# A change to a kernel

A Trainium2 kernel in raw Bass for eight cores. Each change is traced through the code before it is run; then its result is given, and at the end why.

## The inputs

From the reference program:

~~~python
D_MODEL = 1024
BATCH = 8
SEQ = 2048
DEPTH = 1
GRID_W = 64
CTX_LEN = 256
D_POOL = 1024
POOL_GROUPS = 4
POOL_WINDOWS = (2, 4, 8, 16)
POOL_GW = D_POOL // POOL_GROUPS
D_LRU = 1024
LRU_BLOCKS = 8
LRU_BW = D_LRU // LRU_BLOCKS
LRU_CONV_W = 4
LRU_C = 8.0
D_FF = 3 * D_MODEL
FFN_CONV_W = 3
N_MOD = 6
EPS = 1e-6
D_IN = D_POOL + 2 * D_LRU + 2 * D_MODEL
SPLITS = (D_POOL, D_POOL + D_LRU, D_POOL + 2 * D_LRU, D_POOL + 2 * D_LRU + D_MODEL)
def setup_inputs(seed: int = 0) -> dict:
    key = jax.random.key(seed)
    ks = jax.random.split(key, 32)
    f32 = jnp.float32
    def nrm(k, shape, scale):
        return jax.random.normal(k, shape, f32) * scale
    p_lam = jax.random.uniform(ks[19], (DEPTH, 2, D_LRU), f32, 0.9, 0.999)
    return {
        'x': nrm(ks[0], (BATCH, SEQ, D_MODEL), 1.0),
        'c': nrm(ks[1], (BATCH, D_MODEL), 1.0),
        'ctx': nrm(ks[2], (BATCH, CTX_LEN, D_MODEL), 1.0),
        'c_ctx': nrm(ks[3], (D_MODEL,), 1.0),
        'w_mod': nrm(ks[4], (DEPTH, D_MODEL, N_MOD * D_MODEL), D_MODEL ** -0.5),
        'b_mod': nrm(ks[5], (DEPTH, N_MOD * D_MODEL), 0.01),
        'g_pre_mix': 1.0 + nrm(ks[6], (DEPTH, D_MODEL), 0.05),
        'g_post_mix': 1.0 + nrm(ks[7], (DEPTH, D_MODEL), 0.05),
        'g_pre_ffn': 1.0 + nrm(ks[8], (DEPTH, D_MODEL), 0.05),
        'g_post_ffn': 1.0 + nrm(ks[9], (DEPTH, D_MODEL), 0.05),
        'w_in': nrm(ks[10], (DEPTH, D_MODEL, D_IN), D_MODEL ** -0.5),
        'pool_w': nrm(ks[11], (DEPTH, POOL_GROUPS, POOL_GW, POOL_GW), POOL_GW ** -0.5),
        'pool_scale': 1.0 + nrm(ks[12], (DEPTH, D_POOL), 0.1),
        'lru_conv_w': nrm(ks[13], (DEPTH, LRU_CONV_W, D_LRU), LRU_CONV_W ** -0.5),
        'lru_conv_b': nrm(ks[14], (DEPTH, D_LRU), 0.01),
        'lru_wa': nrm(ks[15], (DEPTH, 2, LRU_BLOCKS, LRU_BW, LRU_BW), LRU_BW ** -0.5),
        'lru_ba': nrm(ks[16], (DEPTH, 2, D_LRU), 0.01),
        'lru_wx': nrm(ks[17], (DEPTH, 2, LRU_BLOCKS, LRU_BW, LRU_BW), LRU_BW ** -0.5),
        'lru_bx': nrm(ks[18], (DEPTH, 2, D_LRU), 0.01),
        'lru_lambda': jnp.log(p_lam) - jnp.log1p(-p_lam),
        'w_proj_pool': nrm(ks[20], (DEPTH, D_POOL, D_MODEL), D_POOL ** -0.5),
        'w_proj_lru': nrm(ks[21], (DEPTH, D_LRU, D_MODEL), D_LRU ** -0.5),
        'w_out': nrm(ks[22], (DEPTH, D_MODEL, D_MODEL), D_MODEL ** -0.5),
        'w_up': nrm(ks[23], (DEPTH, D_MODEL, 2 * D_FF), D_MODEL ** -0.5),
        'ffn_conv_w': nrm(ks[24], (DEPTH, FFN_CONV_W, FFN_CONV_W, 1, D_FF), 1.0 / FFN_CONV_W),
        'ffn_conv_b': nrm(ks[25], (DEPTH, D_FF), 0.01),
        'w_down': nrm(ks[26], (DEPTH, D_FF, D_MODEL), D_FF ** -0.5),
    }
~~~

## The kernel

This version passes the check below. Parts that the changes do not touch are left out, as marked.

~~~python
import numpy as np
from contextlib import ExitStack
import concourse.bass as bass
import concourse.mybir as mybir
from concourse.bass_utils import run_bass_kernel_spmd
F32 = mybir.dt.float32
BF16 = mybir.dt.bfloat16
AF = mybir.ActivationFunctionType
ALU = mybir.AluOpType
NCORES = 8
D = 1024
T = 2048
CT = 256
TT = T + CT
EPS = 1e-6
KB = 1024
AW = 53200
POOL_WINDOWS = (2, 4, 8, 16)
SEGS = [(0, 256)] + [(256 + 512 * i, 512) for i in range(4)]
_VEC_SPEC = [("g_pre_mix", 8), ("g_post_mix", 8), ("g_pre_ffn", 8), ("g_post_ffn", 8), ("pool_scale", 8),
             ("lru_conv_w", 32), ("lru_conv_b", 8), ("lru_ba", 16), ("lru_bx", 16), ("lru_lambda", 16),
             ("ffn_conv_w", 216), ("ffn_conv_b", 24), ("b_mod", 48)]
VOFF = {}
# ... lines 24 to 27 left out
NV = _o
class Count:
    def __init__(self, sem, keys, step=1):
        self.sem, self.step, self.n = sem, step, 0
        self.at = {k: step * (i + 1) for i, k in enumerate(keys)}
        assert len(self.at) == len(keys)
    def __getitem__(self, key):
        return self.sem, self.at[key]
    def tick(self, key):
        self.n += self.step
        assert self.at[key] == self.n, (key, self.at[key], self.n)
        return self.sem, self.step
    @property
    def last(self):
        return self.sem, self.step * len(self.at)
class Carve:
    def __init__(self, arena, base, size):
        self.arena, self.end, self.cur = arena, base + size, base
    def _take(self, nbytes):
        off = self.cur
        self.cur = (off + nbytes + 63) // 64 * 64
        assert off % 4 == 0 and self.cur <= self.end, ("carve overflow", self.cur, self.end)
        return off
    def f(self, n):
        off = self._take(4 * n)
        return self.arena[:, off // 4: off // 4 + n]
    def b(self, n):
        off = self._take(2 * n)
        return self.arena[:, off // 4: off // 4 + n // 2].bitcast(BF16)
def build_program():
    nc = bass.Bass("TRN2", target_bir_lowering=False)
    def din(name, shape):
        return nc.dram_tensor(name, shape, F32, kind="ExternalInput").ap()
# ... lines 61 to 75 left out
    outT = nc.dram_tensor("outT", [D, T], F32, kind="ExternalOutput").ap()
    wupS = nc.dram_tensor("wupS", [24, 128, 2048], BF16, kind="Internal").ap()
    wdnS = nc.dram_tensor("wdnS", [8, 128, 3072], BF16, kind="Internal").ap()
    woutS = nc.dram_tensor("woutS", [8, 128, 1024], BF16, kind="Internal").ap()
    es = ExitStack()
    with es:
        arena = es.enter_context(nc.sbuf_tensor("arena", [128, AW], F32))
        ps = [es.enter_context(nc.psum_tensor("ps%d" % i, [128, 512], F32)) for i in range(8)]
        def count(name, keys, step=1):
            return Count(es.enter_context(nc.semaphore(name)), list(keys), step)
        def rows(ap, c):
            return ap.rearrange("p (r c) -> p r c", c=c)
        R_H = (0, 36 * KB)
        R_Y = (36 * KB, 64 * KB)
        R_S = (100 * KB, 84 * KB)
        R_W = (184 * KB, AW * 4 - 184 * KB)
# ... lines 92 to 102 left out
        W_DYN = (cw.cur, R_W[0] + R_W[1] - cw.cur)
        def V(name, i=0, n=1):
            o = VOFF[name] + i
            return vecs[:, o:o + n]
# ... lines 107 to 110 left out
        def MOD(which, c, r=0):
            return mod3[:, which * 8 + c, r:r + 1]
# ... lines 113 to 121 left out
        sdb = cy.f(512)
        xa3 = [rows(xa[si], SEGS[si][1]) for si in range(5)]
        xT3 = xT.rearrange("(c p) t -> p c t", p=128)
        cT3 = ctxT.rearrange("(c p) t -> p c t", p=128)
        oT3 = outT.rearrange("(c p) t -> p c t", p=128)
        h3 = rows(Carve(arena, *R_H).b(8 * TT), TT)
        cy = Carve(arena, *R_Y)
        ypool3 = rows(cy.b(8 * T), T)
        ylru3 = rows(cy.b(8 * T), T)
        cwd = Carve(arena, *W_DYN)
        lruw = cwd.b(4096)
        poolw = cwd.b(2048)
        winb = [cwd.b(1024) for _ in range(3)]
        cs = Carve(arena, *R_S)
        cnt3 = rows(cs.f(T), 64)
        PQ = [[cs.f(47 * 79), cs.f(47 * 79)] for _ in range(2)]
        dbf = [cs.b(T), cs.b(T)]
        cs = Carve(arena, *R_S)
        LOFF = 264
        upad = cs.b(2320)
        dgw = cs.b(32 * 128)
        m2b = cs.f(TT)
        xcb = m2b[:, 0:TT // 2].bitcast(BF16)
        xc = cs.f(TT)
        m2 = [cs.f(TT), m2b]
        ra = [cs.f(TT), cs.f(TT)]
        ib = [cs.f(TT), cs.f(TT)]
        gel = cs.f(T)
        cs = Carve(arena, *R_S)
        m3 = rows(cs.b(8 * T), T)
        S_C2 = cs.cur
        sgb = [[cs.f(512), cs.f(512)] for _ in range(2)]
        t12 = [[cs.f(512), cs.f(512)] for _ in range(2)]
        cwd = Carve(arena, *W_DYN)
        c1w = [[cwd.b(1024) for _ in range(4)] for _ in range(2)]
        cs = Carve(arena, S_C2, R_S[0] + R_S[1] - S_C2)
        sq2 = [cs.f(640), cs.f(640)]
        tm2 = [cs.f(640), cs.f(640)]
        sd2 = cs.f(640)
        rstd2 = cs.f(640)
        gpad = [cs.f(660) for _ in range(4)]
        mixB = cs.f(8 * 640)
        ssum2 = cs.f(640)
        prod = [cs.f(512)]
        cb = Carve(arena, 0, R_H[1] + R_Y[1])
        xt13 = rows(cb.f(8 * 640), 640)
        mixA = cb.f(8 * 640)
        hf3 = rows(cb.b(8 * 640), 640)
        a3 = rows(cb.b(24 * 512), 512)
        wupb = [cb.b(2048) for _ in range(3)]
        wdnb = [cb.b(3072) for _ in range(2)]
        prod.append(cb.f(512))
        mix3s = [rows(m, 640) for m in (mixA, mixB)]
        f3s = [rows(m[:, 0:8 * 512], 512) for m in (mixA, mixB)]
        gp3s = [rows(g, 66) for g in gpad]
        cwd = Carve(arena, *W_DYN)
        accb = [cwd.f(512) for _ in range(4)]
        acc3s = [rows(a, 64) for a in accb]
        wupb.append(cwd.b(2048))
        woutb = [cwd.b(1024) for _ in range(3)]
        XLOAD = {1: 0, 2: 1, 4: 2, 6: 3, 8: 4}
        XSTAT = {3: 0, 5: 1, 7: 2, 9: 3, 11: 4}
        G, N8, R4, R5, R2 = range(4), range(8), range(4), range(5), range(2)
        PASSES = [[1 << i for i in range(w.bit_length() - 1)] for w in POOL_WINDOWS]
        def by_pool(j):
            return j % 4 == 3
        def geom(tl):
            r0, r1 = max(8 * tl - 1, 0), min(8 * tl + 9, 32)
            ntok = (r1 - r0) * 64
            return r0, ntok, [(0, 512), (512, ntok - 512)]
        def pool_views(g, cl):
            w = POOL_WINDOWS[g]
            n = (32 + w - 1) * (64 + w - 1)
            return [rows(PQ[cl][i][:, 0:n], 64 + w - 1) for i in R2]
        def zero_borders(g, cl):
            w = POOL_WINDOWS[g]
            hw, Hp, Wp = w // 2, 32 + w - 1, 64 + w - 1
            Pv, Qv = pool_views(g, cl)
            out = [Pv[:, 0:hw, :], Pv[:, hw:hw + 32, 0:hw]]
            if hw > 1:
                out += [Pv[:, hw + 32:Hp, :], Pv[:, hw:hw + 32, hw + 64:Wp]]
            if w in (2, 8):
                out.append(Qv[:, 0:hw, 0:64])
                if hw > 1:
                    out.append(Qv[:, hw + 32:Hp, 0:64])
            return out
        win_order = [("u", 2 * g + cl) for g in G for cl in R2] + [("zu", 0)]
        for n in N8:
            win_order += [("zg", n)] + ([("zu", n + 1)] if n < 7 else [])
        win_at = {k: i for i, k in enumerate(win_order)}
        win_row = {k: (k[1] if k[0] == "u" else 8 + k[1] if k[0] == "zu" else 16 + k[1]) for k in win_order}
        d_vecs, d_ident, d_cc, d_cn1 = [count(n, [0], 16) for n in ("d_vecs", "d_ident", "d_cc", "d_cn1")]
        d_wmod = [count("d_wmod%d" % i, range(i, 12, 2), 16) for i in R2]
        d_x = [count("d_x%d" % i, [0], 16) for i in R5]
        d_lruw, d_poolw = count("d_lruw", R2, 16), count("d_poolw", [0], 16)
        d_win = [count("d_win%d" % i, win_order[i::3], 16) for i in range(3)]
        d_cast = count("d_cast", range(48), 16)
        d_c1w = [[count("d_c1w%d%d" % (s, i), range(s, 8, 2), 16) for i in R4] for s in R2]
        wo_keys = [(tl, oc) for tl in R4 for oc in N8]
        wup_keys = [(tl, j) for tl in R4 for j in range(24)]
        d_wo = [count("d_wo%d" % i, wo_keys[i::3], 16) for i in range(3)]
        d_wup = [count("d_wup%d" % i, wup_keys[i::4], 16) for i in range(4)]
        d_wdn = [count("d_wdn%d" % i, wo_keys[i::2], 16) for i in R2]
        d_xt = [count("d_xt%d" % c, R4, 16) for c in N8]
        d_out = count("d_out", R4, 16)
        pe_done = es.enter_context(nc.semaphore("pe_done"))
        s_ssil, s_modfm = count("s_ssil", [0]), count("s_modfm", [0])
        s_modrow = count("s_modrow", range(12))
# ... lines 230 to 235 left out
        s_upad = count("s_upad", [(n, si) for n in N8 for si in R5])
        s_xc = count("s_xc", [(n, si) for n in N8 for si in R5])
        gate_keys = [(n, d, k, si) for n in N8 for d in R2 for k in R2 for si in R5]
        s_gate = count("s_gate", gate_keys)
        s_decay = count("s_decay", [(n, d, i) for n in N8 for d in R2 for i in range(3)])
        s_gel = count("s_gel", [(n, t) for n in N8 for t in R4])
        s_sig = count("s_sig", [(oc, t, i) for oc in N8 for t in R4 for i in R2])
        s_mix = count("s_mix", [(tl, oc, s) for tl in R4 for oc in N8 for s in R2])
        s_sq = count("s_sq", [(tl, w, c) for tl in R4 for w in range(3) for c in N8])
        s_ln = count("s_ln", [(tl, w, s) for tl in R4 for w in range(3) for s in ((0, 1) if w < 2 else (0,))])
        s_rs = count("s_rs", [(tl, w) for tl in R4 for w in range(3)])
        s_hf = count("s_hf", [(tl, c) for tl in R4 for c in N8])
        s_gp = count("s_gp", [(tl, j, s) for tl in R4 for j in range(24) for s in R2])
        s_tap0 = count("s_tap0", wup_keys)
        s_gelu = count("s_gelu", wup_keys)
        s_f = count("s_f", wo_keys)
        s_addA = count("s_addA", [(si, c) for si in R5 for c in range(1, 8)])
        s_xn = count("s_xn", [(si, c) for si in R5 for c in N8])
        s_der = count("s_der", ["b0", "b1", "A1", "A1c", "GG1", "A2", "GG2", "hs1", "hb"])
        s_cn1, s_cnt = count("s_cn1", [0]), count("s_cnt", G)
        pass_keys = [(g, i, cl) for g in G for i in range(2 * len(PASSES[g])) for cl in R2]
        s_pass = count("s_pass", pass_keys)
        s_avg = count("s_avg", [(g, cl) for g in G for cl in R2])
        s_dev = count("s_dev", [(g, cl, t) for g in G for cl in R2 for t in R4])
        s_dgw = count("s_dgw", range(32))
        s_xcb = count("s_xcb", N8)
        s_b = count("s_b", [(n, d, i) for n in N8 for d in R2 for i in R2])
        s_scan = count("s_scan", [(n, d) for n in N8 for d in range(3)])
        s_ylru = count("s_ylru", [(n, i) for n in N8 for i in R2])
        s_m = count("s_m", [(oc, t, i) for oc in N8 for t in R4 for i in range(3)])
        s_add = count("s_add", [(tl, w, c) for tl in R4 for w in range(3) for c in range(1, 8)])
        s_x1 = count("s_x1", [(tl, c, i) for tl in R4 for c in N8 for i in R2])
        s_tn = count("s_tn", [(tl, c) for tl in R4 for c in N8])
        s_tap = count("s_tap", [(tl, p, tap, i) for tl in R4 for p in range(12) for tap in range(1, 9) for i in R2 if not by_pool(2 * p + i)])
        s_a = count("s_a", wup_keys)
        s_o = count("s_o", [(tl, oc, i) for tl in R4 for oc in N8 for i in R2])
        s_ones = count("s_ones", [0])
        s_zero = count("s_zero", [(g, cl, i) for g in G for cl in R2 for i in range(len(zero_borders(g, cl)))])
        s_upz = count("s_upz", [0])
        s_gpz = count("s_gpz", [(k, q) for k in R2 for q in R4])
        s_prod = count("s_prod", [(tl, j, tap) for tl in R4 for j in range(24) if by_pool(j) for tap in range(1, 9)])
        s_ptap = count("s_ptap", [(tl, j, tap) for tl in R4 for j in range(24) if by_pool(j) for tap in range(1, 9)])
        def conv_done(tl, j):
            return s_ptap[tl, j, 8] if by_pool(j) else s_tap[tl, j // 2, 8, j % 2]
        def gate_read(tl, j):
            return s_prod[tl, j, 8] if by_pool(j) else s_tap[tl, j // 2, 8, j % 2]
        def zero_last(g, cl):
            return s_zero[g, cl, len(zero_borders(g, cl)) - 1]
        full, bank = {}, {}
        freed = [None] * 8
        def take(key, by):
            full[key] = len(full) + 1
            bank[key] = b = (len(full) - 1) % 8
            before, freed[b] = freed[b], by
            return ps[b], before
        def pe(e):
            def proj(wt, si, b, n):
                o = SEGS[si][0]
                for k in N8:
                    i = e.matmul(b[:, 0:n], wt[:, k * 128:(k + 1) * 128], h3[:, k, o:o + n], start=k == 0, stop=k == 7)
                i.then_inc(pe_done, 1)
            def stat(key, by, src, n):
                b, before = take(key, by)
                e.wait_ge(*before)
                e.matmul(b[:, 0:n], ones, src, start=True, stop=True).then_inc(pe_done, 1)
            e.wait_ge(*s_ssil[0])
            e.wait_ge(*s_ones[0])
            for blk in range(12):
                b, before = take(("mod", blk), s_modrow[blk])
                e.wait_ge(*d_wmod[blk % 2][blk])
                if before:
                    e.wait_ge(*before)
                for k in N8:
                    i = e.matmul(b[0:2, :], s3[:, k, :], wmb[blk % 2][:, k * 512:(k + 1) * 512], start=k == 0, stop=k == 7)
                i.then_inc(pe_done, 1)
                if blk in XSTAT:
                    si = XSTAT[blk]
                    n = SEGS[si][1]
                    b, before = take(("statA", si), s_rsA[si, 0])
                    if before:
                        e.wait_ge(*before)
                    e.wait_ge(*s_addA[si, 7])
                    e.matmul(b[:, 0:n], ones, ssumA[:, 0:n], start=True, stop=True).then_inc(pe_done, 1)
            b, before = take(("modT", 0), s_modfm[0])
            e.wait_ge(*before)
            e.wait_ge(*d_ident[0])
            for oc in range(48):
                if oc % 4 == 0:
                    e.wait_ge(*s_modrow[oc // 4])
                i = e.matmul(b[:, 2 * oc:2 * oc + 2], modrow[0:2, oc * 128:(oc + 1) * 128], ident[0:2, 0:2], start=True, stop=True)
            i.then_inc(pe_done, 1)
            for g in G:
                for again in R2:
                    for cl in R2:
                        key = ("u", 2 * g + cl)
                        at = win_at[key]
                        e.wait_ge(*d_win[at % 3][key])
                        for t in R4:
                            by = s_dev[g, cl, t] if again else s_upool[g, cl, t]
                            b, before = take(("u", again, g, cl, t), by)
                            e.wait_ge(*before)
                            if g == 0:
                                e.wait_ge(*s_h[1 + t, 7])
# ... lines 339 to 352 left out
            for n in N8:
# ... lines 354 to 360 left out
                for si, (o, nn) in enumerate(SEGS):
                    base = o if si == 0 else LOFF - 2 + (o - 256)
                    b, before = take(("cv", n, si), s_xc[n, si])
                    e.wait_ge(*before)
# ... lines 365 to 384 left out
            for oc in N8:
                for t in R4:
                    c = slice(512 * t, 512 * t + 512)
                    for i, src in enumerate((ypool3, None, ylru3, None)):
                        by = s_sig[oc, t, i // 2] if i % 2 else s_m[oc, t, i // 2]
                        b, before = take(("c1", oc, t, i), by)
                        e.wait_ge(*before)
                        if t == 0:
                            e.wait_ge(*d_c1w[oc % 2][i][oc])
                        if src is None:
                            proj(c1w[oc % 2][i], 1 + t, b, 512)
                        else:
                            for k in N8:
                                j = e.matmul(b[:, :], c1w[oc % 2][i][:, k * 128:(k + 1) * 128], src[:, k, c], start=k == 0, stop=k == 7)
                            j.then_inc(pe_done, 1)
            def mixes(tl):
                r0, ntok, subs = geom(tl)
                for oc in N8:
                    wi = (8 * tl + oc) % 3
                    e.wait_ge(*d_wo[wi][tl, oc])
                    for s, (so, sn) in enumerate(subs):
                        b, before = take(("wo", tl, oc, s), s_mix[tl, oc, s])
                        e.wait_ge(*before)
                        for k in N8:
                            i = e.matmul(b[:, 0:sn], woutb[wi][:, k * 128:(k + 1) * 128],
                                         m3[:, k, r0 * 64 + so:r0 * 64 + so + sn], start=k == 0, stop=k == 7)
                        i.then_inc(pe_done, 1)
            def norm(tl, w, subs):
                e.wait_ge(*s_add[tl, w, 7])
                for s, (so, sn) in enumerate(subs):
                    stat(("st", tl, w, s), s_ln[tl, w, s], ssum2[:, so:so + sn], sn)
            e.wait_ge(*s_m.last)
            mixes(0)
            for tl in R4:
# ... lines 419 to 425 left out
                for p in range(12):
                    for j in (2 * p, 2 * p + 1):
                        wi = (24 * tl + j) % 4
                        e.wait_ge(*d_wup[wi][tl, j])
                        for s, (so, sn) in enumerate(subs):
                            b, before = take(("fg", tl, j, s), s_gp[tl, j, s])
                            e.wait_ge(*before)
                            for k in N8:
                                i = e.matmul(b[:, 0:sn], wupb[wi][:, k * 128:(k + 1) * 128], hf3[:, k, so:so + sn], start=k == 0, stop=k == 7)
                            i.then_inc(pe_done, 1)
                    for j in (2 * p, 2 * p + 1):
                        wi = (24 * tl + j) % 4
                        b, before = take(("fu", tl, j), s_a[tl, j])
                        e.wait_ge(*before)
                        for k in N8:
# ... lines 441 to 443 left out
                for oc in N8:
                    e.wait_ge(*d_wdn[oc % 2][tl, oc])
                    b, before = take(("dn", tl, oc), s_f[tl, oc])
                    e.wait_ge(*before)
                    for k in range(24):
# ... lines 449 to 451 left out
        def act(e):
            def filled(key):
                e.wait_ge(pe_done, full[key])
                return ps[bank[key]]
            e.wait_ge(*d_cc[0])
            e.activation(out=ssil, in_=ccs, func=AF.Silu).then_inc(*s_ssil.tick(0))
            for blk in range(12):
                b = filled(("mod", blk))
                e.activation(out=modrow[0:2, blk * 512:(blk + 1) * 512], in_=b[0:2, :], func=AF.Identity).then_inc(*s_modrow.tick(blk))
                if blk in XSTAT:
                    si = XSTAT[blk]
                    o, n = SEGS[si]
                    e.wait_ge(*d_x[si][0])
                    for c in N8:
                        if c == 0:
                            if si:
                                e.wait_ge(pe_done, full["statA", si - 1])
                            dst = ssumA
                        else:
                            if c > 2:
                                e.wait_ge(*s_addA[si, c - 2])
                            dst = sqb[c % 2]
                        e.activation(out=dst[:, 0:n], in_=xa3[si][:, c, :], func=AF.Square).then_inc(*s_sqA.tick((si, c)))
                    b = filled(("statA", si))
                    e.activation(out=sdb[:, 0:n], in_=b[:, 0:n], func=AF.Ln, scale=1.0 / D, bias=EPS).then_inc(*s_rsA.tick((si, 0)))
                    e.wait_ge(*s_rsA[si, 0])
                    e.activation(out=rstdA[:, o:o + n], in_=sdb[:, 0:n], func=AF.Exp, scale=-0.5).then_inc(*s_rsA.tick((si, 1)))
            b = filled(("modT", 0))
            e.activation(out=modfm, in_=b[:, 0:96], func=AF.Identity).then_inc(*s_modfm.tick(0))
            e.wait_ge(*d_vecs[0])
            e.activation(out=le, in_=V("lru_lambda", 0, 16), func=AF.Exp, scale=-1.0).then_inc(*s_lam.tick(0))
            e.wait_ge(*s_lam[0])
            e.activation(out=lsp, in_=le, func=AF.Ln, bias=1.0).then_inc(*s_lam.tick(1))
            e.wait_ge(*s_der["GG2"])
            for si, (o, n) in enumerate(SEGS):
                for c in N8:
                    sc, r = (A1c, 1) if si == 0 else (A1, 0)
                    e.wait_ge(*s_xn[si, c])
                    e.activation(out=h3[:, c, o:o + n], in_=xa3[si][:, c, :], func=AF.Identity, bias=MOD(0, c, r),
                                 scale=sc[:, c:c + 1]).then_inc(*s_h.tick((si, c)))
            for g, w in enumerate(POOL_WINDOWS):
                hw = w // 2
                for cl in R2:
                    e.wait_ge(*zero_last(g, cl))
                    for t in R4:
                        b = filled(("u", 0, g, cl, t))
                        e.activation(out=pool_views(g, cl)[0][:, hw + 8 * t:hw + 8 * t + 8, hw:hw + 64], in_=rows(b[:, :], 64),
                                     func=AF.Identity).then_inc(*s_upool.tick((g, cl, t)))
                for ol in R2:
                    for t in R4:
                        b = filled(("pw", g, ol, t))
                        if g + ol + t == 0:
                            e.wait_ge(*s_h.last)
                        e.activation(out=ypool3[:, 2 * g + ol, 512 * t:512 * t + 512], in_=b[:, :], func=AF.Identity,
                                     scale=V("pool_scale", 2 * g + ol)).then_inc(*s_ypool.tick((g, ol, t)))
            e.wait_ge(*s_upz[0])
            for n in N8:
                if n:
                    e.wait_ge(pe_done, full["cv", n - 1, 4])
                for si, (o, nn) in enumerate(SEGS):
                    po = 2 + o if si == 0 else LOFF + (o - 256)
                    b = filled(("zu", n, si))
                    e.activation(out=upad[:, po:po + nn], in_=b[:, 0:nn], func=AF.Identity).then_inc(*s_upad.tick((n, si)))
                if n:
                    e.wait_ge(*s_b[n - 1, 1, 1])
                for si, (o, nn) in enumerate(SEGS):
                    b = filled(("cv", n, si))
                    e.activation(out=xc[:, o:o + nn], in_=b[:, 0:nn], func=AF.Identity, bias=V("lru_conv_b", n)).then_inc(*s_xc.tick((n, si)))
                e.wait_ge(*s_der["hb"])
                for d in R2:
# ... lines 522 to 524 left out
                    for kind, dst in ((0, ra[d]), (1, ib[d])):
                        hb = hbias[:, kind * 16 + d * 8 + n:kind * 16 + d * 8 + n + 1]
                        for si, (o, nn) in enumerate(SEGS):
                            b = filled(("gate", n, d, kind, si))
                            e.activation(out=dst[:, o:o + nn], in_=b[:, 0:nn], func=AF.Tanh, bias=hb, scale=0.5).then_inc(*s_gate.tick((n, d, kind, si)))
                    hs = hs1[:, d * 8 + n:d * 8 + n + 1]
                    e.wait_ge(*s_gate[n, d, 0, 4])
                    e.activation(out=ra[d], in_=ra[d], func=AF.Exp, bias=hs, scale=hs).then_inc(*s_decay.tick((n, d, 0)))
                    e.wait_ge(*s_decay[n, d, 0])
                    e.activation(out=m2[d], in_=ra[d], func=AF.Square).then_inc(*s_decay.tick((n, d, 1)))
                    e.wait_ge(*s_decay[n, d, 1])
                    e.activation(out=m2[d], in_=m2[d], func=AF.Sqrt, scale=-0.25, bias=0.25).then_inc(*s_decay.tick((n, d, 2)))
                for t in R4:
                    b = filled(("zg", n, t))
                    e.activation(out=gel[:, 512 * t:512 * t + 512], in_=b[:, :], func=AF.Gelu_apprx_tanh).then_inc(*s_gel.tick((n, t)))
            e.wait_ge(*s_ylru.last)
            for oc in N8:
                for t in R4:
                    p = t % 2
                    for i in R2:
# ... lines 545 to 547 left out
                        elif oc:
                            e.wait_ge(*s_m[oc - 1, t + 2, i])
                        e.activation(out=sgb[p][i], in_=b[:, :], func=AF.Sigmoid).then_inc(*s_sig.tick((oc, t, i)))
            def mixes(tl):
                for oc in N8:
                    for s, (so, sn) in enumerate(geom(tl)[2]):
                        b = filled(("wo", tl, oc, s))
                        e.activation(out=mix3s[tl % 2][:, oc, so:so + sn], in_=b[:, 0:sn], func=AF.Identity).then_inc(*s_mix.tick((tl, oc, s)))
            def square(tl, w, c, src, ntok):
                if c == 0:
                    if (tl, w) != (0, 0):
                        key = ("st", tl, w - 1) if w else ("st", tl - 1, 2)
                        e.wait_ge(pe_done, full[key + ((1,) if w else (0,))])
                    dst = ssum2
                else:
                    if c > 2:
                        e.wait_ge(*s_add[tl, w, c - 2])
                    elif (tl, w) != (0, 0):
                        e.wait_ge(*s_add[(tl, w - 1, 5 + c) if w else (tl - 1, 2, 5 + c)])
                    dst = sq2[c % 2]
                e.activation(out=dst[:, 0:ntok], in_=src, func=AF.Square).then_inc(*s_sq.tick((tl, w, c)))
            def rstd(tl, w, subs):
                if (tl, w) != (0, 0):
                    e.wait_ge(*s_rs[(tl, w - 1) if w else (tl - 1, 2)])
                for s, (so, sn) in enumerate(subs):
                    b = filled(("st", tl, w, s))
                    e.activation(out=sd2[:, so:so + sn], in_=b[:, 0:sn], func=AF.Ln, scale=1.0 / D, bias=EPS).then_inc(*s_ln.tick((tl, w, s)))
                e.wait_ge(*s_ln[tl, w, len(subs) - 1])
                if w == 1:
                    e.wait_ge(*s_x1[tl, 7, 0])
                elif w == 2:
                    e.wait_ge(*s_tn[tl, 7])
                elif tl:
                    e.wait_ge(*s_o[tl - 1, 7, 0])
                ntok = subs[-1][0] + subs[-1][1]
                e.activation(out=rstd2[:, 0:ntok], in_=sd2[:, 0:ntok], func=AF.Exp, scale=-0.5).then_inc(*s_rs.tick((tl, w)))
            e.wait_ge(*s_m.last)
            mixes(0)
            for tl in R4:
                r0, ntok, subs = geom(tl)
                f3, mix3 = f3s[tl % 2], mix3s[tl % 2]
                for c in N8:
                    e.wait_ge(*s_mix[tl, c, 1])
                    square(tl, 0, c, mix3[:, c, 0:ntok], ntok)
                rstd(tl, 0, subs)
                if tl < 3:
                    if tl:
                        e.wait_ge(*d_out[tl - 1])
                    mixes(tl + 1)
                for c in N8:
                    e.wait_ge(*s_x1[tl, c, 1])
                    square(tl, 1, c, xt13[:, c, 0:ntok], ntok)
                rstd(tl, 1, subs)
                if tl:
                    e.wait_ge(pe_done, full["fu", tl - 1, 23])
                for c in N8:
                    e.wait_ge(*s_tn[tl, c])
                    e.activation(out=hf3[:, c, 0:ntok], in_=tm2[c % 2][:, 0:ntok], func=AF.Identity, bias=MOD(3, c),
                                 scale=A2[:, c:c + 1]).then_inc(*s_hf.tick((tl, c)))
                def gelus(p):
                    for i in R2:
                        j = 2 * p + i
                        e.wait_ge(*conv_done(tl, j))
                        e.activation(out=accb[j % 4], in_=accb[j % 4], func=AF.Gelu_apprx_tanh).then_inc(*s_gelu.tick((tl, j)))
                if tl in (0, 3):
                    e.wait_ge(*s_gpz[tl // 3, 3])
                for p in range(12):
                    for i in R2:
                        j = 2 * p + i
                        q = j % 4
                        row = r0 - (8 * tl - 1)
                        if p > 1:
                            e.wait_ge(*gate_read(tl, j - 4))
                        elif tl:
                            e.wait_ge(*gate_read(tl - 1, j + 20))
                        for s, (so, sn) in enumerate(subs):
                            b = filled(("fg", tl, j, s))
                            e.activation(out=gp3s[q][:, row:row + sn // 64, 1:65], in_=rows(b[:, 0:sn], 64), func=AF.Identity).then_inc(*s_gp.tick((tl, j, s)))
                            row += sn // 64
                        e.wait_ge(*s_gp[tl, j, 1])
                        if p > 1:
                            e.wait_ge(*s_a[tl, j - 4])
                        elif tl:
                            e.wait_ge(*s_a[tl - 1, j + 20])
                        e.activation(out=acc3s[q], in_=gp3s[q][:, 0:8, 0:64], func=AF.Identity, bias=V("ffn_conv_b", j),
                                     scale=V("ffn_conv_w", j)).then_inc(*s_tap0.tick((tl, j)))
                    if p:
                        gelus(p - 1)
                    if p % 2:
                        for tap in range(1, 9):
                            dy, dx = tap // 3, tap % 3
                            if tap > 2:
                                e.wait_ge(*s_ptap[tl, j, tap - 2])
                            elif j > 3:
                                e.wait_ge(*s_ptap[tl, j - 4, tap + 6])
                            elif tl:
                                e.wait_ge(*s_ptap[tl - 1, 23, tap + 6])
                            e.activation(out=rows(prod[tap % 2], 64), in_=gp3s[q][:, dy:dy + 8, dx:dx + 64], func=AF.Identity,
                                         scale=V("ffn_conv_w", tap * 24 + j)).then_inc(*s_prod.tick((tl, j, tap)))
                gelus(11)
                for oc in N8:
                    b = filled(("dn", tl, oc))
                    e.activation(out=f3[:, oc, :], in_=b[:, :], func=AF.Identity).then_inc(*s_f.tick((tl, oc)))
                    e.wait_ge(*s_f[tl, oc])
                    square(tl, 2, oc, f3[:, oc, :], 512)
                rstd(tl, 2, [(0, 512)])
        def dve(e):
            for blk in range(12):
                if blk in XSTAT:
                    si = XSTAT[blk]
                    o, n = SEGS[si]
                    for c in range(1, 8):
                        e.wait_ge(*s_sqA[si, c])
                        if c > 1:
# ... lines 662 to 682 left out
            e.wait_ge(*s_h.last)
            e.wait_ge(pe_done, full["modT", 0])
            for g, w in enumerate(POOL_WINDOWS):
                hw = w // 2
# ... lines 687 to 691 left out
                views = [pool_views(g, cl) for cl in R2]
                np_ = len(PASSES[g])
                for i in range(2 * np_):
                    k = PASSES[g][i % np_]
                    for cl in R2:
                        src, dst = views[cl][i % 2], views[cl][1 - i % 2]
                        if i == 0:
                            e.wait_ge(*s_upool[g, cl, 3])
                        else:
                            e.wait_ge(*s_pass[g, i - 1, cl])
                        if i < np_:
                            nl = 64 + w - 1 - (2 * k - 1)
                            o, a, b = (dst[:, hw:hw + 32, 0:nl], src[:, hw:hw + 32, 0:nl], src[:, hw:hw + 32, k:k + nl])
                        else:
                            nr = 32 + w - 1 - (2 * k - 1)
                            o, a, b = dst[:, 0:nr, 0:64], src[:, 0:nr, 0:64], src[:, k:k + nr, 0:64]
                        e.tensor_tensor(out=o, in0=a, in1=b, op=ALU.add).then_inc(*s_pass.tick((g, i, cl)))
                e.wait_ge(*s_cnt[g])
                for cl in R2:
# ... lines 711 to 713 left out
                    if g:
                        e.wait_ge(pe_done, full["pw", g - 1, 1, 3])
                    for t in R4:
                        e.wait_ge(pe_done, full["u", 1, g, cl, t])
                        e.tensor_tensor(out=rows(dbf[cl][:, 512 * t:512 * t + 512], 64), in0=views[cl][1][:, 8 * t:8 * t + 8, 0:64],
                                        in1=rows(ps[bank["u", 1, g, cl, t]][:, :], 64), op=ALU.subtract).then_inc(*s_dev.tick((g, cl, t)))
            e.wait_ge(*s_dev.last)
            e.wait_ge(*d_ident[0])
            for i in range(32):
                e.tensor_scalar(out=dgw[:, i * 128:(i + 1) * 128], in0=ident, scalar1=V("lru_conv_w", i), scalar2=None, op0=ALU.mult).then_inc(*s_dgw.tick(i))
            e.wait_ge(pe_done, full["pw", 3, 1, 3])
            for n in N8:
                if n:
# ... lines 727 to 729 left out
                for d in R2:
# ... lines 731 to 736 left out
                    if d == 0:
                        e.tensor_tensor_scan(out=ib[0], data0=ra[0], data1=ib[0], initial=0.0, op0=ALU.mult, op1=ALU.add).then_inc(*s_scan.tick((n, 0)))
                    else:
                        e.tensor_tensor_scan(out=ib[1][:, 0:256][:, ::-1], data0=ra[1][:, 0:256][:, ::-1], data1=ib[1][:, 0:256][:, ::-1],
                                             initial=0.0, op0=ALU.mult, op1=ALU.add).then_inc(*s_scan.tick((n, 1)))
# ... lines 742 to 750 left out
            for oc in N8:
                for t in R4:
# ... lines 753 to 757 left out
                    for i in R2:
                        e.wait_ge(pe_done, full["c1", oc, t, 2 * i])
                        e.wait_ge(*s_sig[oc, t, i])
                        e.tensor_tensor(out=t12[p][i], in0=ps[bank["c1", oc, t, 2 * i]][:, :], in1=sgb[p][i], op=ALU.mult).then_inc(*s_m.tick((oc, t, i)))
                    e.wait_ge(*s_m[oc, t, 1])
                    e.tensor_tensor(out=m3[:, oc, 512 * t:512 * t + 512], in0=t12[p][0], in1=t12[p][1], op=ALU.add).then_inc(*s_m.tick((oc, t, 2)))
            def adds(tl, w, ntok):
                for c in range(1, 8):
                    e.wait_ge(*s_sq[tl, w, c])
                    if c > 1:
                        e.wait_ge(*s_add[tl, w, c - 1])
                    e.tensor_tensor(out=ssum2[:, 0:ntok], in0=ssum2[:, 0:ntok], in1=sq2[c % 2][:, 0:ntok], op=ALU.add).then_inc(*s_add.tick((tl, w, c)))
            for tl in R4:
# ... lines 771 to 788 left out
                for c in N8:
                    if c > 1:
                        e.wait_ge(*s_hf[tl, c - 2])
                    else:
                        e.wait_ge(*s_x1[tl, 6 + c, 1])
                    e.tensor_tensor(out=tm2[c % 2][:, 0:ntok], in0=xt13[:, c, 0:ntok], in1=rstd2[:, 0:ntok], op=ALU.mult).then_inc(*s_tn.tick((tl, c)))
                def mults(p):
                    for j in (2 * p, 2 * p + 1):
                        e.wait_ge(pe_done, full["fu", tl, j])
                        e.wait_ge(*s_gelu[tl, j])
                        e.tensor_tensor(out=a3[:, j, :], in0=accb[j % 4], in1=ps[bank["fu", tl, j]][:, :], op=ALU.mult).then_inc(*s_a.tick((tl, j)))
                if tl:
                    e.wait_ge(pe_done, full["dn", tl - 1, 7])
                for p in range(12):
                    for tap in range(1, 9):
                        dy, dx = tap // 3, tap % 3
                        for i in R2:
# ... lines 806 to 809 left out
                            if tap == 1:
                                e.wait_ge(*s_tap0[tl, j])
                            else:
                                e.wait_ge(*s_tap[tl, p, tap - 1, i])
                            e.scalar_tensor_tensor(out=acc3s[q], in0=gp3s[q][:, dy:dy + 8, dx:dx + 64], scalar=V("ffn_conv_w", tap * 24 + j), in1=acc3s[q],
                                                   op0=ALU.mult, op1=ALU.add).then_inc(*s_tap.tick((tl, p, tap, i)))
                        if tap == 1 and p:
# ... lines 817 to 820 left out
                for oc in N8:
                    tm = tm2[oc % 2]
                    if oc > 1:
                        e.wait_ge(*s_o[tl, oc - 2, 1])
                    else:
                        e.wait_ge(*s_hf[tl, 6 + oc])
                    e.tensor_tensor(out=tm[:, 0:512], in0=f3[:, oc, :], in1=rstd2[:, 0:512], op=ALU.mult).then_inc(*s_o.tick((tl, oc, 0)))
# ... lines 828 to 830 left out
        def pool(e):
            e.memset(ones, 1.0).then_inc(*s_ones.tick(0))
            e.wait_ge(pe_done, full["modT", 0])
            e.wait_ge(*s_h.last)
            for i in R2:
                e.dma_start(out=lruw[:, 2048 * i:2048 * i + 2048], in_=lruw_d[:, 2048 * i:2048 * i + 2048]).then_inc(*d_lruw.tick(i))
            e.dma_start(out=poolw, in_=poolw_d[:, :]).then_inc(*d_poolw.tick(0))
            def load_win(key, before):
                i = win_at[key]
                if before:
                    e.wait_ge(pe_done, full[before])
                e.dma_start(out=winb[i % 3], in_=win[win_row[key]]).then_inc(*d_win[i % 3].tick(key))
            cast = [0]
            def casts():
                for _ in range(5):
                    i = cast[0]
                    if i < 48:
                        if i < 8:
                            o, s = woutS[i], wout[i]
                        elif i < 32:
                            o, s = wupS[i - 8], wup[i - 8]
                        else:
                            c = slice(0, 2048) if i % 2 == 0 else slice(2048, 3072)
                            o, s = wdnS[(i - 32) // 2][:, c], wdown[(i - 32) // 2][:, c]
                        e.dma_start(out=o, in_=s).then_inc(*d_cast.tick(i))
                        cast[0] += 1
            last_use = []
            for g in G:
# ... lines 859 to 863 left out
                for cl in R2:
                    i = 2 * g + cl
                    load_win(("u", i), last_use[i - 3] if i > 2 else None)
                    last_use.append(("u", 1, g, cl, 3))
                casts()
            e.wait_ge(*s_dev.last)
            e.wait_ge(pe_done, full["pw", 3, 1, 3])
            e.memset(upad, 0.0).then_inc(*s_upz.tick(0))
            load_win(("zu", 0), last_use[5])
            last_use.append(("zu", 0, 4))
            for n in N8:
# ... lines 875 to 879 left out
                casts()
            e.wait_ge(pe_done, full["zg", 7, 3])
            for oc in N8:
                for i, s in enumerate((wpp[oc], win[24 + oc], wpl[oc], win[32 + oc])):
                    if oc > 1:
                        e.wait_ge(pe_done, full["c1", oc - 2, 3, i])
                    e.dma_start(out=c1w[oc % 2][i], in_=s).then_inc(*d_c1w[oc % 2][i].tick(oc))
            e.wait_ge(*s_m.last)
            for q in R4:
                e.memset(gpad[q], 0.0).then_inc(*s_gpz.tick((0, q)))
            for tl in R4:
# ... lines 891 to 894 left out
                for j in range(24):
                    if by_pool(j):
                        e.wait_ge(*s_tap0[tl, j])
                        for tap in range(1, 9):
                            e.wait_ge(*s_prod[tl, j, tap])
                            if tap > 1:
                                e.wait_ge(*s_ptap[tl, j, tap - 1])
                            e.tensor_tensor(out=accb[j % 4], in0=accb[j % 4], in1=prod[tap % 2], op=ALU.add).then_inc(*s_ptap.tick((tl, j, tap)))
        def sp(e):
            e.dma_start(out=vecs, in_=vecs_d[:, :]).then_inc(*d_vecs.tick(0))
            e.dma_start(out=ident, in_=ident_d[:, :]).then_inc(*d_ident.tick(0))
            e.dma_start(out=ccs, in_=cc[:, :]).then_inc(*d_cc.tick(0))
            for blk in range(12):
                if blk > 1:
                    e.wait_ge(pe_done, full["mod", blk - 2])
                e.dma_start(out=wmb[blk % 2], in_=wmod[blk]).then_inc(*d_wmod[blk % 2].tick(blk))
                if blk in XLOAD:
                    si = XLOAD[blk]
                    o, n = SEGS[si]
                    e.dma_start(out=xa3[si], in_=cT3[:, :, :] if si == 0 else xT3[:, :, o - 256:o - 256 + n]).then_inc(*d_x[si].tick(0))
            e.dma_start(out=cn1, in_=cnt_d[0:1, :].partition_broadcast(128)).then_inc(*d_cn1.tick(0))
            def load_wo(tl):
                for oc in N8:
                    u = 8 * tl + oc
                    if u > 2:
                        v = u - 3
                        e.wait_ge(pe_done, full["wo", v // 8, v % 8, 1])
                    e.dma_start(out=woutb[u % 3], in_=woutS[oc]).then_inc(*d_wo[u % 3].tick((tl, oc)))
            e.wait_ge(*d_cast.last)
            e.wait_ge(pe_done, full["c1", 7, 3, 3])
            load_wo(0)
            for tl in R4:
# ... lines 927 to 933 left out
                for j in range(24):
                    u = 24 * tl + j
                    if u > 3:
                        v = u - 4
                        e.wait_ge(pe_done, full["fu", v // 24, v % 24])
                    e.dma_start(out=wupb[u % 4], in_=wupS[j]).then_inc(*d_wup[u % 4].tick((tl, j)))
                for oc in N8:
                    u = 8 * tl + oc
                    if u > 1:
                        v = u - 2
                        e.wait_ge(pe_done, full["dn", v // 8, v % 8])
                    e.dma_start(out=wdnb[u % 2], in_=wdnS[oc]).then_inc(*d_wdn[u % 2].tick((tl, oc)))
                e.wait_ge(*s_o[tl, 7, 1])
# ... lines 947 to 955 left out
def _fm(v, nch):
    v = np.asarray(v, np.float32)
    lead = v.shape[:-1]
    r = v.reshape(lead + (nch, 128))
    r = np.moveaxis(r, -1, 0)
    return np.ascontiguousarray(r.reshape(128, -1))
def _wtile(w, kch, och):
    w = np.asarray(w, np.float32)
    r = w.reshape(kch, 128, och, 128).transpose(2, 1, 0, 3)
    return np.ascontiguousarray(r.reshape(och, 128, kch * 128))
def _window_counts():
    out = np.zeros((4, 96), np.float32)
    for gi, w in enumerate(POOL_WINDOWS):
        def cnt1(n):
            pos = np.arange(n)
            lo = np.clip(pos - w // 2, 0, n)
            hi = np.clip(pos + w - w // 2, 0, n)
            return (hi - lo).astype(np.float32)
        out[gi, 0:32] = cnt1(32)
        out[gi, 32:96] = cnt1(64)
    return out.reshape(1, 384)
# ... lines 977 to 1015 left out
_CACHE = {}
def kernel(**inputs):
    in_maps = prep_inputs(**inputs)
    if "nc" not in _CACHE:
        _CACHE["nc"] = build_program()[0]
    nc = _CACHE["nc"]
    res = run_bass_kernel_spmd(nc, in_maps, core_ids=list(range(NCORES)))
    out = np.stack([np.asarray(r["outT"], np.float32).T for r in res.results], axis=0)
    return np.ascontiguousarray(out.astype(np.float32))
~~~

## The check

Each version is built for the chip and then run in the instruction-level simulator with its race detector on. The run must end, and the outputs must be finite and agree with the reference within bounds. A version can fail by a data race, a semaphore race, a deadlock, NaN or inf, wrong values, a read of memory that it has not written, or a refusal by the build. The simulator fills memory that was never written with NaN and refuses most reads of bytes that still belong to an earlier tile.

## Change 1, to the kernel above

~~~diff
--- before.py
+++ after.py
@@ -176,7 +176,8 @@
         gp3s = [rows(g, 66) for g in gpad]
         cwd = Carve(arena, *W_DYN)
         accb = [cwd.f(512) for _ in range(4)]
-        acc3s = [rows(a, 64) for a in accb]
+        accs = [ps[5][:, :], ps[6][:, :], ps[7][:, :], accb[3]]
+        acc3s = [rows(a, 64) for a in accs]
         wupb.append(cwd.b(2048))
         woutb = [cwd.b(1024) for _ in range(3)]
         XLOAD = {1: 0, 2: 1, 4: 2, 6: 3, 8: 4}
@@ -283,9 +284,14 @@
             return s_zero[g, cl, len(zero_borders(g, cl)) - 1]
         full, bank = {}, {}
         freed = [None] * 8
+        turn = [0]
         def take(key, by):
             full[key] = len(full) + 1
-            bank[key] = b = (len(full) - 1) % 8
+            if key[0] == "fu":
+                bank[key] = b = 3 + key[2] % 2
+            else:
+                bank[key] = b = turn[0] % (3 if key[0] in ("wo", "st", "fg", "dn") else 8)
+                turn[0] = b + 1
             before, freed[b] = freed[b], by
             return ps[b], before
         def pe(e):
@@ -608,7 +614,7 @@
                     for i in R2:
                         j = 2 * p + i
                         e.wait_ge(*conv_done(tl, j))
-                        e.activation(out=accb[j % 4], in_=accb[j % 4], func=AF.Gelu_apprx_tanh).then_inc(*s_gelu.tick((tl, j)))
+                        e.activation(out=accb[j % 4], in_=accs[j % 4], func=AF.Gelu_apprx_tanh).then_inc(*s_gelu.tick((tl, j)))
                 if tl in (0, 3):
                     e.wait_ge(*s_gpz[tl // 3, 3])
                 for p in range(12):
~~~

### Trace

1. The hunks.
- Hunk 1: `accs = [ps[5][:, :], ps[6][:, :], ps[7][:, :], accb[3]]`. `acc3s` is now built on three PSUM banks and one SBUF buffer.
- Hunk 2: `take` gives "fu" banks 3 and 4 by parity of j, gives "wo", "st", "fg" and "dn" banks 0–2, and rotates over 8 for the rest, through `turn`.
- Hunk 3: the gelu reads `accs[j % 4]` and writes `accb[j % 4]`.

2. Operands. `ps[i]` is [128,512] F32, so `rows(.., 64)` is [128,8,64], the shape of `gp3s[q][:, 0:8, 0:64]`. For q = 0..2 the tap0 ACTIVATE reads SBUF and writes fp32 to PSUM. The DVE tap has `in0` in SBUF, `in1=acc3s[q]` in PSUM and its output in PSUM. The Trainium skill's PSUM page allows VectorE only one PSUM tensor input, and this is one. `mults` reads `accb[j % 4]` (SBUF) and the "fu" bank, again one. GpSimd cannot touch PSUM: `by_pool(j)` holds only for j%4 == 3, and pool uses `accb[3]`, still SBUF and equal to `accs[3]`. Legal.

3. Who writes `accb[0..2]` before `mults` reads them? The gelu does, and `e.wait_ge(*s_gelu[tl, j])` precedes the read. For q = 3 the gelu stays in place.

4. Does PE still write banks 5–7 while they hold accumulators? After "c1" the only take keys in the printed code are "wo", "st", "fg", "fu" and "dn", giving banks 0–4. The last "c1" reads of 5–7 are DVE's `s_m` and ACT's sigmoids. ACT passes `e.wait_ge(*s_m.last)` before its first tap0. That covers DVE's reads, and each of those followed its `s_sig` and `full` waits. Some lines of the final phase (419–425, 449–451) are left out; the `norm` and `mixes` definitions use only these keys.

5. Order within bank 5, j = 0, 4, 8. ACT tap0(0) ticks `s_tap0`; DVE tap 1 waits for it; taps 2–8 each wait for `s_tap[.., tap - 1, i]`; the gelu waits for `conv_done`, which is tap 8. Can tap0(4), p = 2, overlap the gelu's read of j = 0? It waits `s_a[tl, 0]`, whose multiply waited `s_gelu[tl, 0]`. At tl = 1, j = 0 it waits `s_a[0, 20]`. The same wait lets gelu(4) rewrite `accb[0]`. ACT and DVE therefore never share a bank unordered.

6. Banks 3 and 4. "fu" (0,0) takes bank 3, and its `before` is the last "c1" reader there. (0,1) takes bank 4. (0,2) takes bank 3 again and waits `s_a[0,0]`; (1,0) waits `s_a[0,22]`. DVE's read is thus complete before PE overwrites. Banks 0–2: each take waits for the previous reader's `s_mix`, `s_ln`, `s_gp` or `s_f`, and `stat` waits too. The last 8-way readers there are recorded in `freed` as well.

7. Does the tighter "fu" reuse deadlock? PE issues fg(p), then fu(p), which waits `s_a` of p-1. DVE's `mults(p - 1)` appears to sit behind `if tap == 1 and p:` (its body is left out). It needs tap0(p) and gelu(p-1). ACT reaches both after fg(p), which PE issued before fu(p). ACT's tap0(p) needs `s_a` of p-2, already given during p-1. No cycle. At p = 11, gelus(11) needs the taps of 11 only; the final multiplies then release "dn".

8. Three banks for "fg": one p fills four. The fourth waits the first's `s_gp`, which ACT ticks after `gate_read(tl, j - 4)`, a tap of p-2. ACT can then go to tap0(2p), needing `s_a` of p-2, without the fourth fill. That advances.

9. Three banks for "wo": sixteen or fewer fills per tile exceeded eight banks already, so PE depended on ACT draining. SP's `load_wo` reaches u = 7 after "wo" (0,4,1), the tenth fill, which now needs seven `s_mix` instead of two. ACT's `mixes(0)` needs only `s_m.last` and the fills. For later tiles `d_out[tl - 1]` comes from an earlier SP iteration. "dn" is drained by ACT in PE's order, after gelus(11), and its `square` waits on DVE adds rather than on later PE work.

10. `pe_done` values: `full[key] = len(full) + 1` still counts takes in PE issue order, one increment each. `turn[0] % 8` for the early phases repeats 0..7 exactly as `(len(full) - 1) % 8` did, since "fu" comes only later. Counts agree.

11. Values: the accumulators stay fp32, and tap0 overwrites the whole bank (8×64 = 512), so stale "c1" data is not added. `has_written` bits affect only matmuls, and PE does not return to 5–7.

12. No fault follows from the printed lines. The riskiest access is ACT's tap0 write to banks 5–7 after another tile's gelu; `e.wait_ge(*s_a[tl, j - 4])` closes it. The reuse of banks 3 and 4 is closed by `before`. The forecast is a pass, with the unseen DVE lines as the remaining risk.

Verdict before the run: it passes the check (chance of passing: 88 in 100).

### Result

The version passed the check. It also gave the right result on a Trainium2 chip.

## Why change 1 passed

A near version deadlocked:

~~~text
DeadlockException: Deadlock detected!
simulate(): machine quiescent with 5 timeline(s) still parked — deadlock:
  Core 0: PE waits for DVE, DVE waits for ACT, ACT waits for PE.
  Core 0: PE is stuck at I-3763 (EventSemaphore, just before kernel.py:437): s_a (Sem186) is 0 and must be >= 1. DVE I-11741 (TensorTensor, kernel.py:802) would add 1, but comes 1 instruction after I-11740, where DVE is stuck; 95 more instructions would add to it.
[cut]
~~~

From that version to this one:

~~~diff
--- before.py
+++ after.py
@@ -288,6 +288,9 @@
         def take(key, by):
             full[key] = len(full) + 1
-            bank[key] = b = turn[0] % (5 if key[0] in ("wo", "st", "fg", "fu", "dn") else 8)
-            turn[0] = b + 1
+            if key[0] == "fu":
+                bank[key] = b = 3 + key[2] % 2
+            else:
+                bank[key] = b = turn[0] % (3 if key[0] in ("wo", "st", "fg", "dn") else 8)
+                turn[0] = b + 1
             before, freed[b] = freed[b], by
             return ps[b], before
~~~

The easiest place to break was PE's bank wait in `take`, once `accs` keeps `ps[5]`, `ps[6]` and `ps[7]` and leaves five banks. Each p fills four "fg" keys, then two "fu" keys.

In the near version all of these turned modulo 5. The fifth fill of p = 0 is ("fu", 0, 0). Four fills after fu(0,1), the fill ("fg", 0, 3, 1) lands on the same bank as fu(0,0), so PE waits for `s_a[0, 0]`. This matches "s_a (Sem186) is 0 and must be >= 1".

The rest of the cycle is likely as follows, since the message does not name these waits. DVE would add that count, but I-11740, just before the multiply I-11741, waits for ACT: `e.wait_ge(*s_gelu[tl, j])`. ACT issues `gelus(p - 1)` only after tap0 of both j of p = 1, and so still needs fg(0,3,1).

`bank[key] = b = 3 + key[2] % 2` breaks this. "fg" now turns over banks 0 to 2 and waits only for earlier ACT reads, while fu(0,2) asks for `s_a[0, 0]` after every "fg" of p = 1 is issued. The rule comes from the code: a wait must not need work that its own engine feeds later.

The trace in hindsight. The forecast was right. Steps 7 and 8 decided it: fu(p) is issued after fg(p), and "fg" fills wait only for ACT's reads, mostly `s_gp`.

Two steps contain loose or false words. Step 9 is only loose in "sixteen or fewer fills per tile": `geom` always gives two subs, so 8 × 2 is exactly sixteen. Step 12 names tap0 "after another tile's gelu" and closes it with `s_a[tl, j - 4]`, which covers p > 1 in one tl; across tl the wait is `s_a[tl - 1, j + 20]`, as step 5 has it.

Step 7 leaned on the unprinted body after `if tap == 1 and p:`, and step 9 on the unprinted SP transfer that ticks `d_out` (ACT's wait for it is printed). The passing run settles both doubts in the simulator, and the chip run agrees with the result.

To carry over. When PSUM banks are withdrawn from a rotation, list the fills of one trip in the issuing engine's order, and for each reused bank check whether its release needs a fill issued later on that engine. Buffers released late by a chain through other engines may need banks of their own.
